# A change to a kernel

A Trainium2 kernel in raw Bass. Each change is traced through the code before it is run; then its result is given, and at the end why.

## The inputs

From the reference program:

~~~python
D_MODEL = 1024
BATCH = 1
SEQ = 256
DEPTH = 2
GRID_W = 64
CTX_LEN = 256
HEAD_DIM = 64
N_HEADS_A = 8
N_KV_A = 2
N_HEADS_B = 8
N_KV_B = 2
N_HEADS_N = 8
BRANCH_WIDTH = 8 * HEAD_DIM
N_BRANCHES = 3
Q_BLOCK = 128
WINDOW = 128
NA_ROWS = 8
NA_COLS = 16
ROPE_THETA = 10000.0
N_EXPERTS = 16
N_GROUPS = 4
EXPERTS_PER_GROUP = N_EXPERTS // N_GROUPS
TOP_K = 2
D_FF_EXPERT = 512
EPS = 1e-6
NEG_INF = -1e30
ATTN_SCALE = HEAD_DIM ** -0.5
IN_SPLITS = (N_HEADS_A * HEAD_DIM, N_KV_A * HEAD_DIM, N_KV_A * HEAD_DIM,
             N_HEADS_B * HEAD_DIM, N_KV_B * HEAD_DIM, N_KV_B * HEAD_DIM,
             N_HEADS_N * HEAD_DIM, N_HEADS_N * HEAD_DIM, N_HEADS_N * HEAD_DIM,
             N_BRANCHES * D_MODEL)
IN_COLS = sum(IN_SPLITS)
IN_OFFSETS = tuple(int(o) for o in np.cumsum(IN_SPLITS)[:-1])
kernel_name = 'hybrid_dit_parallel_attn_moe'
_drawn_inputs = setup_inputs
def setup_inputs(seed: int = 0) -> dict:
    key = jax.random.key(seed)
    ks = jax.random.split(key, 24)
    def nrm(k, shape, s):
        return jax.random.normal(k, shape, jnp.float32) * s
    return {
        'x': nrm(ks[0], (BATCH, SEQ, D_MODEL), 1.0),
        'c': nrm(ks[1], (BATCH, D_MODEL), 1.0),
        'ctx': nrm(ks[2], (BATCH, CTX_LEN, D_MODEL), 1.0),
        'c_ctx': nrm(ks[3], (D_MODEL,), 1.0),
        'w_mod': nrm(ks[4], (DEPTH, D_MODEL, 6 * D_MODEL), 0.5 * D_MODEL ** -0.5),
        'b_mod': nrm(ks[5], (DEPTH, 6 * D_MODEL), 0.02),
        'norm1': 1.0 + nrm(ks[6], (DEPTH, D_MODEL), 0.1),
        'norm2': 1.0 + nrm(ks[7], (DEPTH, D_MODEL), 0.1),
        'w_in': nrm(ks[8], (DEPTH, D_MODEL, IN_COLS), D_MODEL ** -0.5),
        'q_norm_a': 1.0 + nrm(ks[9], (DEPTH, HEAD_DIM), 0.1),
        'k_norm_a': 1.0 + nrm(ks[10], (DEPTH, HEAD_DIM), 0.1),
        'sink_b': nrm(ks[11], (DEPTH, N_HEADS_B), 1.0),
        'rpb_n': nrm(ks[12], (DEPTH, N_HEADS_N, 2 * NA_ROWS - 1, 2 * NA_COLS - 1), 0.5),
        'w_branch': nrm(ks[13], (DEPTH, N_BRANCHES, BRANCH_WIDTH, D_MODEL), BRANCH_WIDTH ** -0.5),
        'w_out': nrm(ks[14], (DEPTH, D_MODEL, D_MODEL), D_MODEL ** -0.5),
        'w_router': nrm(ks[15], (D_MODEL, N_EXPERTS), D_MODEL ** -0.5),
        'router_bias': nrm(ks[16], (N_EXPERTS,), 0.01),
        'w_e_gate': nrm(ks[17], (DEPTH, N_EXPERTS, D_MODEL, D_FF_EXPERT), D_MODEL ** -0.5),
        'w_e_up': nrm(ks[18], (DEPTH, N_EXPERTS, D_MODEL, D_FF_EXPERT), D_MODEL ** -0.5),
        'w_e_down': nrm(ks[19], (DEPTH, N_EXPERTS, D_FF_EXPERT, D_MODEL), D_FF_EXPERT ** -0.5),
        'final_norm': 1.0 + nrm(ks[20], (D_MODEL,), 0.1),
    }
def setup_inputs(seed=0):
    import zlib
    import numpy as np
    out = dict(_drawn_inputs(seed))
    spreads = {}
    factors = {'q_norm_a': 5.666, 'k_norm_a': 3.109, 'sink_b': 8.0}
    for name, (base, spread) in spreads.items():
        noise = np.random.default_rng([zlib.crc32(name.encode()), seed]).standard_normal(out[name].shape)
        drawn = base * np.exp(spread * noise) if base else spread * noise
        out[name] = jnp.asarray(drawn.astype(out[name].dtype))
    for name, factor in factors.items():
        out[name] = (out[name] * factor).astype(out[name].dtype)
    return out
~~~

## The kernel

This version passes the check below. Parts that the changes do not touch are left out, as marked.

~~~python
from contextlib import ExitStack
import concourse.bass as bass
from concourse import mybir
F32 = mybir.dt.float32
F16 = mybir.dt.float16
BF16 = mybir.dt.bfloat16
I32 = mybir.dt.int32
ALU = mybir.AluOpType
ACT = mybir.ActivationFunctionType
AX = mybir.AxisListType.X
P = 128
D = 1024
KD = D // P
L = 2
SEQ, CTX = 256, 256
NT = (SEQ + CTX) // P
NLAT = SEQ // P
DH = 64
H = 8
NB = 3
BW = H * DH
GRID_W = 64
CW = 512
NE = 16
NBIAS = 4
NPROB = 6
HALF = P // 2
HEAVY = (7, 2)
NG = 4
DFF = 512
CAP = P
PASS = NE * CAP
NMOD = 6 * D // CW
RING = (0, 1, 3, 4, 2, 5)
AHEAD = 3
H1_ROWS = (6, 7, 8, 9)
MOD_GAP = 8
MOD_BANK = (0, 1, 2, 3, 0, 1, 2, 3, 0, 1, 2, 3, 0, 4, 5, 0, 4, 5, 3, 4, 0, 1, 2, 3)
SLOTS = 6
UNIT = KD * CW
EPS = 1e-6
NEG = -1e30
A, B, N = range(NB)
Q_COL = (0, 768, 1536)
KV_COL = (512, 1280)
KN_COL, VN_COL, GATE_COL = 2048, 2560, 3072
T_IDENT = 0
T_ROPEC = T_IDENT + P
T_ROPES = T_ROPEC + NLAT * DH
T_IOTA = T_ROPES + NLAT * DH
T_RANK = T_IOTA + P
T_EBASE = T_RANK + NE
T_EPS = T_EBASE + NE
T_COLS = T_EPS + 1
M_BAND = 0
M_COLWIN = M_BAND + NLAT * CW
M_COLS = M_COLWIN + SEQ
H_PRE = 0
H_ONE = H_PRE + P
H_TOK = H_ONE + P
H_COLS = H_TOK + NT
def queries(l):
    return range(NT if l == 0 else NLAT)
def proj_units(l):
    nq = len(queries(l))
    return [("kvab", NT), ("qa", nq), ("qb", nq), ("kn", NT), ("vn", NT), ("qn", nq)]
def proj_jobs(l):
    return [(u, t) for u, n in proj_units(l) for t in range(n)]
def att_pairs(l):
    return [(b, t, j) for b in range(NB) for t in queries(l) for j in range(H // 2)]
def head(b, j, side):
    return 2 * j + side if b == N else 4 * side + j
NAT = [sum(sum(u != "vn" for u, _ in proj_jobs(x)) for x in range(l + 1)) for l in range(L)]
def biased(b, t):
    return b == B or (b == N and t < NLAT)
def merge_jobs(l):
    return [(n, half, t) for n in range(NB) for half in range(2) for t in queries(l)]
def before(jobs, l):
    return sum(len(jobs(x)) for x in range(l))
def full_rows(l, q):
    if q < 2:
        return True
    return q % 2 == 0 if l == 0 else q < 2 + HEAVY[l]
def first_row(l, q):
    return sum(CAP if full_rows(l, i) else HALF for i in range(q))
def fulls(n):
    return sum(full_rows(*divmod(i, NE)) for i in range(n))
def y_stores(l, q):
    return sum(1 if full_rows(*divmod(i, NE)) else 2 for i in range(NE * l + q + 1) if i % 2 == q % 2)
def stored_before(l, q):
    return y_stores(l, q) - (1 if full_rows(l, q) else 2)
def out_jobs(l):
    return [(t, half) for t in queries(l) for half in range(2)]
def plan_units():
# ... lines 95 to 97 left out
    def put(key, slot, dmas):
        order.append((key, slot, last[slot]))
        total[slot] += 16 * dmas
        landed[key] = (slot, total[slot])
        last[slot] = key
    for l in range(L):
        order = []
        names = [("mod", l, j) for j in range(MOD_GAP * l, NMOD)]
        names += [(u, l) for u, _ in proj_units(l)]
        names += [(x, l) for n in range(NB) for x in (f"wb{n}", f"g{n}0", f"g{n}1")] + [("wo0", l), ("wo1", l)]
        if l == 0:
            names += [("mod", 1, j) for j in range(MOD_GAP)]
        first = SLOTS - len(names) % SLOTS if l == 0 else 0
        for i, name in enumerate(names):
# ... lines 112 to 118 left out
def build(nc, t_in, out):
    x, c, ctx_in, c_ctx = t_in["x"], t_in["c"], t_in["ctx"], t_in["c_ctx"]
    sections, landed, held = plan_units()
    mod_d = nc.dram_tensor("mod_d", [L, 2, 6 * D], F32, kind="Internal").ap()
    hs_d = [nc.dram_tensor(f"hs_d{l}", [first_row(l, NE) + (NT - 1) * PASS, D], F32, kind="Internal").ap() for l in range(L)]
    h2_d = [nc.dram_tensor(f"h2_d{l}", [len(queries(l)) * P, D], F32, kind="Internal").ap() for l in range(L)]
    y_d = [nc.dram_tensor(f"y_d{l}", [first_row(l, NE) + (NT - 1) * PASS, D], F32, kind="Internal").ap() for l in range(L)]
    with ExitStack() as es:
        def sb(name, shape, dt=F32):
            return es.enter_context(nc.sbuf_tensor(name + "_sb", shape, dt))
        def sem(name):
            return es.enter_context(nc.semaphore(name))
        ring = sb("ring", [P, SLOTS, KD, CW])
        X = sb("X", [P, NT, D])
        HT = sb("HT", [P, KD, NT * P])
        QR = sb("QR", [P, NB * 4 * NT * P])
        KR = sb("KR", [P, 6 * D])
        MB = sb("MB", [P, 4 * D])
        WK = sb("WK", [P, 2 * D])
        tab = sb("tab", [P, T_COLS])
        tabh = sb("tabh", [P, H_COLS], F16)
        masks = sb("masks", [P, M_COLS], BF16)
        wr = sb("wr", [P, KD, NE])
        gq = sb("gq", [P, 2, DH])
        sink = sb("sink", [P, L, H])
        rbias = sb("rbias", [P, NE])
        ssq = sb("ssq", [P, NT])
        rms = sb("rms", [P, NT])
        rstd = sb("rstd", [P, NT])
        hss = sb("hss", [P, H])
        hrt = sb("hrt", [P, H])
        hrs = sb("hrs", [P, H])
        cT = sb("cT", [P, KD, 2])
        mx = sb("mx", [P, NPROB])
        mx2 = sb("mx2", [P, NPROB])
        nmx = sb("nmx", [P, NPROB])
        psm = sb("psm", [P, NPROB])
        rcp = sb("rcp", [P, NPROB])
        r_m = sb("r_m", [P, NT])
        r_n = sb("r_n", [P, NT])
        r_w = sb("r_w", [P, NT, 2])
        posm = sb("posm", [P, NT, NE])
        selh = sb("selh", [P, NT, NE], F16)
        slot_i = sb("slot_i", [P, 2, NT], I32)
        order = sb("order", [P, NE], I32)
        sp_idx = sb("sp_idx", [P, 1], I32)
        sp_pad = sb("sp_pad", [P, 1])
        cnt = sb("cnt", [P, 1])
        flag = sb("flag", [P, 1], I32)
        bank = [es.enter_context(nc.psum_tensor(f"bank{i}", [P, CW], F32)) for i in range(8)]
        ident = tab[:, T_IDENT:T_IDENT + P]
        WR = [ring[:, s] for s in range(SLOTS)]
        wdown = [ring[:, s].rearrange("p a b -> p (a b)").rearrange("p (k n) -> p k n", k=4) for s in range(SLOTS)]
        qT = [QR[:, b * 4 * NT * P:(b + 1) * 4 * NT * P].rearrange("p (j n) -> p j n", j=4) for b in range(NB)]
        kT = [KR[:, 0:512].rearrange("p (j n) -> p j n", j=1), KR[:, 512:1024].rearrange("p (j n) -> p j n", j=1),
              KR[:, 1024:3072].rearrange("p (j n) -> p j n", j=4)]
        vAB = KR[:, 3072:4096].rearrange("p (t b n) -> p t b n", t=NT, b=2)
        vN = KR[:, 4096:6144].rearrange("p (t n) -> p t n", t=NT)
        Y = KR[:, 0:4096].rearrange("p (t n) -> p t n", t=NT)
        gout = KR[:, 4096:6144].rearrange("p (s n) -> p s n", s=2)
        modb = MB[:, :].rearrange("p (s a n) -> p s a n", s=2, a=2)
        r_sc, r_sel, r_key, r_o1, r_o2, r_pos = (
            MB[:, NT * NE * i:NT * NE * (i + 1)].rearrange("p (t e) -> p t e", t=NT) for i in range(6))
        r_o12 = MB[:, NT * NE * 3:NT * NE * 5].rearrange("p (k t e) -> p k t e", k=2, t=NT)
        r_pair = MB[:, 512:512 + NT * NG * 6].rearrange("p (g k) -> p g k", k=6)
        r_g, r_gk = (MB[:, 640 + NT * NG * i:640 + NT * NG * (i + 1)].rearrange("p (t g) -> p t g", t=NT)
                     for i in range(2))
        r_num, r_base, r_light, r_move, r_row, r_rank = (MB[:, 1024 + NE * i:1040 + NE * i] for i in range(6))
        r_more = MB[:, 1280:1280 + NE * NE].rearrange("p (a b) -> p a b", a=NE)
        r_two = MB[:, 1536:1536 + 2 * NT * NE].rearrange("p (k t e) -> p k t e", k=2, t=NT)
        slotf = MB[:, 704:704 + 2 * NT].rearrange("p (k t) -> p k t", k=2)
        nat = [MB[:, 512 * i:512 * i + 512] for i in range(2)]
        hn_a, rope1, rope2, hsq = (MB[:, 512 * i:512 * i + 512] for i in range(2, 6))
        sbank = [bank[0], bank[1], bank[2], bank[7]]
        bias = [WK[:, SEQ * i:SEQ * i + SEQ] for i in range(NBIAS)]
        probs = [MB[:, 520 * i:520 * i + CW + 1] for i in range(NPROB)]
        hn = [WK[:, D * i:D * i + D] for i in range(2)]
        PT = [WK[:, 1024 + 512 * i:1536 + 512 * i].rearrange("p (k q) -> p k q", k=4) for i in range(2)]
        sg = [WK[:, 512 * i:512 * i + 512] for i in range(2)]
        wtmp = [WK[:, 1024 + 512 * i:1536 + 512 * i] for i in range(2)]
        junk = [[MB[:, D * t:D * t + D] for t in range(NT)],
                [WK[:, D * (t % 2):D * (t % 2) + D] for t in range(NT)],
                [QR[:, 4 * D:5 * D], QR[:, 5 * D:6 * D], KR[:, 0:D], KR[:, D:2 * D]]]
        bmod = [QR[0:2, CW * j:CW * j + CW] for j in range(NMOD)] +\
               [QR[0:2, 4 * D + CW * j:4 * D + CW * j + CW] for j in range(4)] +\
               [KR[0:2, CW * j:CW * j + CW] for j in range(4)] + [WK[0:2, CW * j:CW * j + CW] for j in range(4)]
        nrow = [[KR[0:2, 2 * D:3 * D], KR[0:2, 0:D]], [KR[0:2, 2 * D:3 * D]] * 2]
        mrow = [KR[0:2, c0:c0 + CW] for c0 in (3 * D, 3 * D + CW, D, D + CW)]
        crow = X[0:2, 3, :]
        h2n = [QR[:, D * t:D * t + D] for t in range(NT)]
        hg = [QR[:, D * i:D * i + D] for i in range(2)]
        hgT = [QR[:, 2 * D + D * i:3 * D + D * i].rearrange("p (k n) -> p k n", k=KD) for i in range(2)]
        esg = QR[:, 4096:4608]
        ea = QR[:, 4608:5120]
        eaT = QR[:, 5120:5632].rearrange("p (k n) -> p k n", k=4)
        yd = [KR[:, D * i:D * i + D] for i in range(2)]
        sp_oh = QR[:, 5632:5632 + NT * 64].bitcast(F16).rearrange("p (t n) -> p t n", t=NT)
        HTf = HT[:, :, :].rearrange("p a b -> p (a b)")
        ygat = [[W[:, D * (2 * i + k):D * (2 * i + k) + D] for k in range(2)] for W in (HTf, QR) for i in range(2)]
        w_in_slot = [sem(f"w_in_slot{s}") for s in range(SLOTS)]
        tab_in = sem("tab_in")
        const_in = sem("const_in")
        x_in = sem("x_in")
        c_in = sem("c_in")
        bmod_in = [sem(f"bmod_in{l}") for l in range(L)]
        gq_in = sem("gq_in")
        cT_mm = sem("cT_mm")
        cT_ready = sem("cT_ready")
        mod_mm = sem("mod_mm")
        mod_row = sem("mod_row")
        mod_store = [sem(f"mod_store{i}") for i in range(4)]
        modb_in = sem("modb_in")
        gout_in = sem("gout_in")
        sq_done = sem("sq_done")
        rms_done = sem("rms_done")
        dve_step = sem("dve_step")
        hn_ready = sem("hn_ready")
        h_tr = sem("h_tr")
        h_copied = sem("h_copied")
        h2_store = [sem(f"h2_store{i}") for i in range(2)]
        proj_mm = sem("proj_mm")
        hsq_done = sem("hsq_done")
        hms_done = sem("hms_done")
        hrt_done = sem("hrt_done")
        v_used = sem("v_used")
        nat_ready = sem("nat_ready")
        nat_tr = sem("nat_tr")
        nat_copied = sem("nat_copied")
        qk_mm = sem("qk_mm")
        bias_in = [sem(f"bias_in{i}") for i in range(NBIAS)]
        bias_ready = sem("bias_ready")
        nm_ready = sem("nm_ready")
        exp_done = sem("exp_done")
        p_norm = sem("p_norm")
        pt_tr = sem("pt_tr")
        pt_copied = sem("pt_copied")
        pv_mm = sem("pv_mm")
        o_copied = sem("o_copied")
        gate_mm = sem("gate_mm")
        branch_mm = sem("branch_mm")
        sig_ready = sem("sig_ready")
        merged = sem("merged")
        y_tr = sem("y_tr")
        y_copied = sem("y_copied")
        out_mm = sem("out_mm")
        x_att = sem("x_att")
        router_mm = sem("router_mm")
        score_ready = sem("score_ready")
        sel_ready = sem("sel_ready")
        pos_mm = sem("pos_mm")
        slot_ready = sem("slot_ready")
        order_ready = sem("order_ready")
        rows_put = sem("rows_put")
        rows_set = sem("rows_set")
        flag_ready = sem("flag_ready")
        hg_in = [sem(f"hg_in{i}") for i in range(2)]
        hg_tr = sem("hg_tr")
# ... lines 276 to 292 left out
        def releases(key):
            if key[0] == "mod":
                return mod_mm, 2 * (NMOD * key[1] + key[2] + 1)
            if key[0] == "expert":
                _, l, s = key
# ... lines 298 to 315 left out
        def _(eng):
# ... lines 317 to 344 left out
            def expert_source(l, e, j):
                w = t_in[("w_e_gate", "w_e_up", "w_e_down")[j]]
                w = w[l, e] if isinstance(e, int) else w[l, bass.ds(e, 1)].rearrange("o k n -> (o k) n")
                return w.rearrange("(k p) n -> p k n", p=P)
            def load_expert(l, q, e, j):
                slot = 3 * (q % 2) + j
                if q < 2:
                    eng.wait_ge(*releases(held[l, slot][0]))
                else:
                    n = NE * l + q - 1
                    eng.wait_ge((eg_mm, eu_mm, ed_mm)[j], n * (2 if j == 2 else 1))
                dst = wdown[slot] if j == 2 else WR[slot]
                eng.dma_start(dst, expert_source(l, e, j)).then_inc(w_in_slot[slot], 16)
            def load_bias(l, n):
                t, h = divmod(n, H)
                for half in range(2):
                    r = 2 * t + half
                    dst = bias[n % NBIAS][GRID_W * half:GRID_W * half + GRID_W].rearrange("c (i k) -> c i k", i=4)
                    eng.dma_start(dst, t_in["rpb"][l, h, 7 - r:11 - r].rearrange("i c k -> c i k"))\
                        .then_inc(bias_in[n % NBIAS], 16)
            def load_biases(l):
                pairs = att_pairs(l)
                first = before(att_pairs, l) + pairs.index((N, 0, 0))
                eng.wait_ge(nat_copied, NAT[l])
                for n in range(NLAT * H):
                    if n >= NBIAS:
                        eng.wait_ge(nm_ready, 2 * first + n - NBIAS + 1)
                    load_bias(l, n)
            for l in range(L):
                for i, (key, slot, prev) in enumerate(sections[l]):
                    if prev == ("wb0", l):
                        load_biases(l)
                    if l == 0 and i == 1:
                        eng.wait_ge(c_in, 32)
                        eng.wait_ge(tab_in, 16)
                    if l == 0 and AHEAD <= i < NMOD:
                        eng.wait_ge(mod_mm, 2 * (i - AHEAD + 1))
                    if key == ("qa", 1):
                        for t in range(NT):
                            eng.wait_ge(ygat_in[t], 32)
                    load(key, slot, prev)
                for q, j in ((0, 0), (0, 1), (1, 0), (1, 1), (0, 2)):
                    load_expert(l, q, q, j)
                eng.wait_ge(order_ready, l + 1)
                here = 1
                for q in range(2, NE):
                    e = eng.value_load(order[0:1, q:q + 1], min_val=0, max_val=NE - 1)
                    load_expert(l, q, e, 0)
                    load_expert(l, q, e, 1)
                    load_expert(l, q - 1, here, 2)
                    here = e
                load_expert(l, NE - 1, here, 2)
                eng.wait_ge(flag_ready, l + 1)
                most = eng.value_load(flag[0:1, 0:1], min_val=0, max_val=NT * P)
                with eng.If(most > CAP):
                    q = sp[l]
                    for i in range(2):
                        eng.wait_ge(y_out[i], 16 * y_stores(l, NE - 2 + i))
                    with eng.Fori(0, NT - 1) as r:
                        with eng.Fori(0, NE) as e:
                            n = r * NE + e
                            eng.wait_ge(q["onehot"], n + 1)
                            for j in range(3):
                                dst = wdown[2] if j == 2 else WR[j]
                                eng.dma_start(dst, expert_source(l, e, j)).then_inc(q["w_in"], 16)
                    eng.wait_ge(q["w_in"], 48 * NE * (NT - 1))
                    eng.wait_ge(q["stored"], 16 * NE * (NT - 1))
        @block.gpsimd
        def _(eng):
            dma = eng.dma_start
            def load_bmod(l, dst, first):
                n = dst.shape[-1]
                dma(dst, t_in["b_mod"][l, CW * first:CW * first + n].unsqueeze(0).broadcast_to([2, n]))\
                    .then_inc(bmod_in[l], 16)
            def load_norm(l, i):
                dma(nrow[l][i], t_in[("norm1", "norm2")[i]][l].unsqueeze(0).broadcast_to([2, D]))\
                    .then_inc(bmod_in[l], 16)
            def store_mod(l, j):
                i = NMOD * l + j
                eng.wait_ge(mod_row, i + 1)
                dma(mod_d[l, :, CW * j:CW * j + CW], mrow[i % (2 if l else 4)]).then_inc(mod_store[i % 4], 16)
            def mod_stored(count):
                for i in range(4):
                    eng.wait_ge(mod_store[i], 4 * count)
            def load_modb(l, first):
                for s in range(2):
                    for a, part in ((0, first + 1), (1, first)):
                        dma(modb[:, s, a], mod_d[l, s, part * D:(part + 1) * D].unsqueeze(0).broadcast_to([P, D]))\
                            .then_inc(modb_in, 16)
            load_bmod(0, QR[0:2, 0:6 * D], 0)
            load_norm(0, 0)
            load_norm(0, 1)
            for j in range(NMOD):
                store_mod(0, j)
                if j == 3:
                    mod_stored(4)
                    eng.wait_ge(sq_done, NT)
                    load_modb(0, 0)
            dma(masks[:, :], t_in["masks"]).then_inc(const_in, 16)
            dma(tabh[:, :], t_in["tabh"]).then_inc(const_in, 16)
            dma(sink[:, :, :], t_in["sink_b"].unsqueeze(0).broadcast_to([P, L, H])).then_inc(const_in, 16)
            dma(rbias[:, :], t_in["router_bias"].unsqueeze(0).broadcast_to([P, NE])).then_inc(const_in, 16)
            dma(wr[:, :, :], t_in["w_router"].rearrange("(k p) e -> p k e", p=P)).then_inc(const_in, 16)
            def load_gout(l, part):
                for s in range(2):
                    dma(gout[:, s], mod_d[l, s, part * D:(part + 1) * D].unsqueeze(0).broadcast_to([P, D]))\
                        .then_inc(gout_in, 16)
            for l in range(L):
                nq = len(queries(l))
                M0, M = before(att_pairs, l), len(att_pairs(l))
                for i, name in enumerate(("q_norm_a", "k_norm_a")):
                    dma(gq[:, i], t_in[name][l].unsqueeze(0).broadcast_to([P, DH])).then_inc(gq_in, 16)
                if l == 0:
                    eng.wait_ge(const_in, 80)
                eng.wait_ge(nat_copied, NAT[l])
                some = t_in["x"][:, 0:HALF].broadcast_to([first_row(l, NE) // HALF, HALF, D])
                dma(hs_d[l][0:first_row(l, NE)].rearrange("(c p) d -> c p d", p=HALF), some).then_inc(rows_set, 16)
                for n in range(NLAT * H):
                    i = n % NBIAS
                    eng.wait_ge(bias_in[i], 32 * ((l * NLAT * H + n) // NBIAS + 1))
                    eng.tensor_tensor(bias[i], bias[i], masks[:, M_COLWIN:M_COLWIN + SEQ],
                                      ALU.add).then_inc(bias_ready, 1)
                eng.wait_ge(pv_mm, M0 + M)
                mod_stored(NMOD * (l + 1))
                load_gout(l, 2)
                load_modb(l, 3)
                if l == 0:
                    eng.wait_ge(y_tr, nq)
                    load_bmod(1, QR[0:2, 4 * D:6 * D], 0)
                    load_bmod(1, KR[0:2, 0:2 * D], 4)
                    load_norm(1, 0)
                for t in range(nq):
                    eng.wait_ge(hn_ready, NT * (2 * l + 1) + t + 1)
                    dma(h2_d[l][P * t:P * t + P], h2n[t]).then_inc(h2_store[t % 2], 16)
                eng.wait_ge(x_att, before(out_jobs, l) + 2 * nq)
                load_gout(l, 5)
                if l == 0:
                    store_mod(1, 0)
                for i in range(2):
                    eng.wait_ge(h2_store[i], 8 * (NT * l + nq))
                eng.wait_ge(rows_set, 16 * (l + 1))
                eng.wait_ge(slot_ready, l + 1)
                for t in range(nq):
                    for k in range(2):
                        eng.indirect_dma_start(hs_d[l], bass.IndirectOffsetOnAxis(ap=slot_i[:, k, t:t + 1], axis=0),
                                               h2n[t], None).then_inc(rows_put, 16)
                eng.wait_ge(rows_put, 32 * (NT * l + nq))
                def load_rows(q):
                    n = NE * l + q
                    rows = CAP if full_rows(l, q) else HALF
                    if n >= 2:
                        eng.wait_ge(hg_tr, n - 1)
                    dma(hg[q % 2][0:rows], hs_d[l][first_row(l, q):first_row(l, q) + rows]).then_inc(hg_in[q % 2], 16)
                load_rows(0)
                load_rows(1)
                if l == 0:
                    for j in range(1, 5):
                        store_mod(1, j)
                    load_norm(1, 1)
                    for j in range(5, MOD_GAP):
                        store_mod(1, j)
                    eng.wait_ge(flag_ready, 1)
                    load_bmod(1, WK[0:2, 0:2 * D], MOD_GAP)
                    load_modb(1, 0)
                for q in range(NE):
                    if q + 2 < NE:
                        load_rows(q + 2)
                    n = NE * l + q
                    eng.wait_ge(yd_lo, n + 1)
                    eng.wait_ge(yd_hi, fulls(n + 1))
                    if full_rows(l, q):
                        dma(y_d[l][first_row(l, q):first_row(l, q) + CAP], yd[q % 2]).then_inc(y_out[q % 2], 16)
                    else:
                        for half in range(2):
                            rows = slice(first_row(l, q), first_row(l, q) + HALF)
                            dma(y_d[l][rows, CW * half:CW * half + CW],
                                yd[q % 2][HALF * half:HALF * half + HALF, 0:CW]).then_inc(y_out[q % 2], 16)
                for i in range(2):
                    eng.wait_ge(y_out[i], 16 * y_stores(l, NE - 2 + i))
                def gather_outputs(table):
                    for t in range(nq):
                        for k in range(2):
                            eng.indirect_dma_start(ygat[t][k], None, table,
                                                   bass.IndirectOffsetOnAxis(ap=slot_i[:, k, t:t + 1], axis=0))\
                                .then_inc(ygat_in[t], 16)
                eng.wait_ge(flag_ready, l + 1)
                most = eng.value_load(flag[0:1, 0:1], min_val=0, max_val=NT * P)
                with eng.If(most > CAP):
                    q = sp[l]
                    with eng.Fori(0, NT - 1) as r:
                        with eng.Fori(0, NE) as e:
                            n = r * NE + e
                            eng.wait_ge(q["idx"], n + 1)
                            eng.tensor_tensor(sp_pad[:, :], rbias[:, 0:1], rbias[:, 0:1], ALU.add).then_inc(q["pad"], 1)
                            eng.indirect_dma_start(hg[0], None, h2_d[l],
                                                   bass.IndirectOffsetOnAxis(ap=sp_idx[:, 0:1], axis=0))\
                                .then_inc(q["rows_in"], 16)
                            eng.wait_ge(q["pad"], n + 1)
                            eng.wait_ge(q["y"], n + 1)
                            row = r * PASS + e * CAP + first_row(l, NE)
                            dma(y_d[l][bass.ds(row, CAP)], yd[0]).then_inc(q["stored"], 16)
                            eng.wait_ge(q["stored"], 16 * (n + 1))
                    gather_outputs(y_d[l])
                with eng.If(most <= CAP):
                    gather_outputs(y_d[l][0:first_row(l, NE)])
                if l == 0:
                    for j in range(MOD_GAP, NMOD):
                        store_mod(1, j)
            dma(modb[:, 0, 0], t_in["final_norm"].unsqueeze(0).broadcast_to([P, D])).then_inc(const_in, 16)
            for t in range(NLAT):
                eng.wait_ge(hn_ready, NT * 3 + NLAT + t + 1)
                dma(out[0, P * t:P * t + P], hn[t % 2]).then_inc(out_store, 16)
            eng.wait_ge(out_store, 16 * NLAT)
        @block.scalar
        def _(eng):
            act = eng.activation
            eng.dma_start(crow[0:1], c).then_inc(c_in, 16)
            eng.dma_start(crow[1:2], c_ctx.unsqueeze(0)).then_inc(c_in, 16)
            eng.dma_start(tab[:, :], t_in["tab"]).then_inc(tab_in, 16)
            eng.wait_ge(cT_mm, 1)
            act(cT[:, :, :].rearrange("p k s -> p (k s)"), bank[7][:, 0:2 * KD], ACT.Silu).then_inc(cT_ready, 1)
            for t in range(NLAT):
                eng.dma_start(X[:, t], x[0, P * t:P * t + P]).then_inc(x_in, 16)
            for t in range(NLAT):
                eng.dma_start(X[:, NLAT + t], ctx_in[0, P * t:P * t + P]).then_inc(x_in, 16)
            n_norm = 0
            def norm_root(t, squares):
                nonlocal n_norm
                act(squares[t], X[:, t], ACT.Square, accum_out=ssq[:, t:t + 1]).then_inc(sq_done, 1)
                n_norm += 1
                eng.wait_ge(sq_done, n_norm)
                act(rms[:, t:t + 1], ssq[:, t:t + 1], ACT.Sqrt, bias=tab[:, T_EPS:T_EPS + 1], scale=1.0 / D)\
                    .then_inc(rms_done, 1)
            def copy_h(n, t):
                eng.wait_ge(h_tr, n + 1)
                for g in range(2):
                    src = bank[4 + 2 * (t % 2) + g][:, :].rearrange("p (k q) -> p k q", k=4)
                    act(HT[:, 4 * g:4 * g + 4, P * t:P * t + P], src, ACT.Copy).then_inc(h_copied, 1)
            n_sq = 0
            n_nat = 0
            n_v = 0
            for l in range(L):
                nq = len(queries(l))
                if l == 0:
                    eng.wait_ge(tab_in, 16)
                    eng.wait_ge(x_in, 16 * NT)
                for t in range(NT):
                    if l:
                        eng.wait_ge(x_moe, t + 1)
                    norm_root(t, junk[2 * l])
                    if l and t:
                        copy_h(NT * 2 * l + t - 1, t - 1)
                for t in range(NT - 1 if l else 0, NT):
                    copy_h(NT * 2 * l + t, t)
                for i in range(4):
                    eng.wait_ge(mod_store[i], 4 * NMOD * (l + 1))
                jobs = proj_jobs(l)
                late = []
                def copy_nat(u, t):
                    nonlocal n_nat
                    eng.wait_ge(nat_tr, n_nat + 1)
                    src = bank[4 + n_nat % 2][:, :].rearrange("p (j q) -> p j q", j=4)
                    cols = slice(P * t, P * t + P)
                    if u == "kvab":
                        dst = KR[:, 0:1024].rearrange("p (j n) -> p j n", j=2)[:, :, cols]
                        act(dst, src[:, 0:2], ACT.Copy).then_inc(nat_copied, 1)
                    else:
                        dst = kT[N] if u == "kn" else qT["abn".index(u[1])]
                        act(dst[:, :, cols], src, ACT.Copy).then_inc(nat_copied, 1)
                    n_nat += 1
# ... lines 615 to 683 left out
                for t in range(nq):
                    eng.wait_ge(y_tr, (NT * l) + t + 1)
                    for g in range(2):
                        src = bank[4 + 2 * (t % 2) + g][:, :].rearrange("p (k q) -> p k q", k=4)
                        act(HT[:, 4 * g:4 * g + 4, P * t:P * t + P], src, ACT.Copy).then_inc(y_copied, 1)
                for t in range(nq):
                    eng.wait_ge(x_att, before(out_jobs, l) + 2 * (t + 1))
# ... lines 691 to 697 left out
                def copy_hgT(q):
                    n = NE * l + q
                    eng.wait_ge(hg_tr, n + 1)
                    if n >= 2:
                        eng.wait_ge(eu_mm, n - 1)
                    if full_rows(l, q):
                        for g in range(2):
                            src = bank[6 + g][:, :].rearrange("p (k q) -> p k q", k=4)
                            act(hgT[q % 2][:, 4 * g:4 * g + 4], src, ACT.Copy).then_inc(hgT_copied, 1)
                    else:
                        src = bank[6][:, :].rearrange("p (k q) -> p k q", k=KD)
                        act(hgT[q % 2][:, :, 0:HALF], src, ACT.Copy).then_inc(hgT_copied, 1)
                def silu(q):
                    n = NE * l + q
                    eng.wait_ge(eg_mm, n + 1)
                    if n:
                        eng.wait_ge(ea_ready, n)
                    if full_rows(l, q):
                        act(esg, bank[0][:, :], ACT.Silu).then_inc(silu_done, 1)
                    else:
                        act(esg[0:HALF], bank[0][HALF:P, :], ACT.Silu).then_inc(silu_done, 1)
                def store_hi(q):
                    n = NE * l + q
                    if full_rows(l, q):
                        eng.wait_ge(ed_mm, 2 * n + 2)
                        if n >= 2:
                            eng.wait_ge(y_out[q % 2], 16 * stored_before(l, q))
                        act(yd[q % 2][:, CW:D], bank[5][:, :], ACT.Copy).then_inc(yd_hi, 1)
                copy_hgT(0)
                silu(0)
                copy_hgT(1)
                for q in range(1, NE):
                    silu(q)
                    if q + 1 < NE:
                        copy_hgT(q + 1)
                    store_hi(q - 1)
                store_hi(NE - 1)
                eng.wait_ge(flag_ready, l + 1)
                most = eng.value_load(flag[0:1, 0:1], min_val=0, max_val=NT * P)
                with eng.If(most > CAP):
                    q = sp[l]
                    for i in range(2):
                        eng.wait_ge(y_out[i], 16 * y_stores(l, NE - 2 + i))
                    with eng.Fori(0, (NT - 1) * NE) as n:
                        eng.wait_ge(q["hg_tr"], n + 1)
                        for g in range(2):
                            src = bank[6 + g][:, :].rearrange("p (k q) -> p k q", k=4)
                            act(hgT[0][:, 4 * g:4 * g + 4], src, ACT.Copy).then_inc(q["hgT"], 1)
                        eng.wait_ge(q["up_mm"], n + 1)
                        act(esg, bank[0][:, :], ACT.Silu).then_inc(q["silu"], 1)
            for t in range(NLAT):
                eng.wait_ge(x_moe, NT + t + 1)
                norm_root(t, junk[2])
        @block.vector
        def _(eng):
            tt, ts, stt = eng.tensor_tensor, eng.tensor_scalar, eng.scalar_tensor_tensor
            steps = [0]
            def link(ins):
                ins.then_inc(dve_step, 1)
                steps[0] += 1
                eng.wait_ge(dve_step, steps[0])
            def mod_rows(i):
                l, j = divmod(i, NMOD)
                if j == 0:
                    eng.wait_ge(bmod_in[l], 16 * 3)
                if i == NMOD + MOD_GAP:
                    eng.wait_ge(bmod_in[l], 16 * 5)
                eng.wait_ge(mod_mm, 2 * (i + 1))
                n = 2 if l else 4
                if i >= n:
                    eng.wait_ge(mod_store[(i - n) % 4], 16 * ((i - n) // 4 + 1))
                row, b = mrow[i % n], bmod[i]
                made = [bank[MOD_BANK[i]][HALF * side:HALF * side + 2, :] for side in range(2)]
                part, half = divmod(j, 2)
                link(tt(row, made[1], b, ALU.add))
                if part in (1, 4):
                    link(tt(row, row, made[0], ALU.add))
                    stt(row, row, 1.0, nrow[l][part // 4][:, CW * half:CW * half + CW], ALU.add, ALU.mult)\
                        .then_inc(mod_row, 1)
                else:
                    tt(row, row, made[0], ALU.add).then_inc(mod_row, 1)
            n_hn = 0
            n_norm = 0
            def inverse_root(t):
                nonlocal n_norm
                n_norm += 1
                eng.wait_ge(rms_done, n_norm)
                link(eng.reciprocal(rstd[:, t:t + 1], rms[:, t:t + 1]))
            def modulated(t, dst):
                nonlocal n_hn
                s = 0 if t < NLAT else 1
                inverse_root(t)
                if n_hn >= 2:
                    eng.wait_ge(h_tr, n_hn - 1)
                link(stt(dst, X[:, t], rstd[:, t:t + 1], modb[:, s, 0], ALU.mult, ALU.mult))
                tt(dst, dst, modb[:, s, 1], ALU.add).then_inc(hn_ready, 1)
                n_hn += 1
            n_hsq, n_nat = 0, 0
            for i in range(NMOD):
                mod_rows(i)
                if i in H1_ROWS:
                    t = H1_ROWS.index(i)
                    if t == 0:
                        eng.wait_ge(modb_in, 64)
                    modulated(t, hn[t % 2])
            eng.wait_ge(tab_in, 16)
            for l in range(L):
                nq = len(queries(l))
                eng.wait_ge(gq_in, 32 * (l + 1))
                def heads(v, k):
                    return v.rearrange("p (h d) -> p h d", h=k)
                def normed(pb, k, gain, scale_in_root):
                    nonlocal n_hsq
                    eng.wait_ge(hsq_done, n_hsq + 1)
                    link(eng.tensor_reduce(hss[:, 0:k], heads(hsq[:, 0:k * DH], k), AX, ALU.add))
                    if scale_in_root:
                        ts(hss[:, 0:k], hss[:, 0:k], DH * EPS, None, ALU.add).then_inc(hms_done, 1)
                    else:
                        ts(hss[:, 0:k], hss[:, 0:k], 1.0 / DH, EPS, ALU.mult, ALU.add).then_inc(hms_done, 1)
                    n_hsq += 1
                    eng.wait_ge(hrt_done, n_hsq)
                    link(eng.reciprocal(hrs[:, 0:k], hrt[:, 0:k]))
                    o = heads(hn_a[:, 0:k * DH], k)
                    link(tt(o, heads(pb, k), hrs[:, 0:k].unsqueeze(2).broadcast_to([P, k, DH]), ALU.mult))
                    return o, gq[:, gain].unsqueeze(1).broadcast_to([P, k, DH])
                def rotate(v, k, t, dst, view):
                    r1, r2 = rope1[:, 0:k * DH], rope2[:, 0:k * DH]
                    cos = tab[:, T_ROPEC + DH * t:T_ROPEC + DH * t + DH].unsqueeze(1).broadcast_to([P, k, DH])
                    tt(heads(r1, k), heads(v, k), cos, ALU.mult)
                    v5 = v.rearrange("p (h a x i) -> p h a x i", a=2, x=2, i=16)
                    o5 = r2.rearrange("p (h a x i) -> p h a x i", a=2, x=2, i=16)
                    for xx in range(2):
                        c0 = T_ROPES + DH * t + 32 * xx
                        sin = tab[:, c0:c0 + 32].rearrange("p (a i) -> p a i", a=2).unsqueeze(1)\
                            .broadcast_to([P, k, 2, 16])
                        ins = tt(o5[:, :, :, xx], v5[:, :, :, 1 - xx], sin, ALU.mult)
                    link(ins)
                    return tt(view(dst, False), view(r1, True), view(r2, True), ALU.add)
                def pair_view(v, source):
                    if source:
                        return v.rearrange("p (g j d) -> p g j d", g=2, j=4)
                    return v.rearrange("p (j g d) -> p g j d", g=2, j=4)
                def same_view(v, source):
                    return v
# ... lines 842 to 953 left out
                def bc(v, k):
                    return v.unsqueeze(2).broadcast_to([P, nq, k])
                R = [P, nq, NE]
# ... lines 957 to 974 left out
                def per_group(v):
                    return v.rearrange("p t g -> p (t g)").unsqueeze(2).broadcast_to([P, nq * NG, NG])
# ... lines 977 to 988 left out
                if l == 0:
                    mod_rows(NMOD)
                def per_expert(v):
                    return v.unsqueeze(1).broadcast_to(R)
# ... lines 993 to 1053 left out
                if l == 0:
                    for i in range(1, MOD_GAP):
                        mod_rows(NMOD + i)
                def gated(q):
                    n = NE * l + q
                    eng.wait_ge(silu_done, n + 1)
                    eng.wait_ge(eu_mm, n + 1)
                    if n:
                        eng.wait_ge(ea_tr, n)
                    if full_rows(l, q):
                        tt(ea, esg, bank[1][:, :], ALU.mult).then_inc(ea_ready, 1)
                    else:
                        tt(ea[0:HALF], esg[0:HALF], bank[0][0:HALF, :], ALU.mult).then_inc(ea_ready, 1)
                def store_lo(q):
                    n = NE * l + q
                    eng.wait_ge(ed_mm, 2 * n + (1 if full_rows(l, q) else 2))
                    if n >= 2:
                        eng.wait_ge(y_out[q % 2], 16 * stored_before(l, q))
                    eng.tensor_copy(yd[q % 2][:, 0:CW], bank[4][:, :]).then_inc(yd_lo, 1)
                def copy_eaT(q):
                    n = NE * l + q
                    rows = P if full_rows(l, q) else HALF
                    eng.wait_ge(ea_tr, n + 1)
                    eng.tensor_copy(eaT[:, :, 0:rows], bank[2][:, 0:4 * rows].rearrange("p (k q) -> p k q", k=4))\
                        .then_inc(eaT_copied, 1)
# ... lines 1079 to 1111 left out
                def add_experts(t):
                    eng.wait_ge(ygat_in[t], 32 * (l + 1))
                    y0, y1 = ygat[t]
                    link(ts(y0, y0, r_w[:, t, 0:1], None, ALU.mult))
                    link(stt(y0, y1, r_w[:, t, 1:2], y0, ALU.mult, ALU.add))
                    link(tt(y0, y0, gout[:, 0 if t < NLAT else 1], ALU.mult))
                    tt(X[:, t], X[:, t], y0, ALU.add).then_inc(x_moe, 1)
                    eng.wait_ge(x_moe, NT * l + t + 1)
                if l == 0:
                    for t in range(NT):
                        if t < 2:
                            mod_rows(NMOD + MOD_GAP + t)
                        add_experts(t)
                        if t == 1:
# ... lines 1126 to 1128 left out
                        if t == 1:
                            mod_rows(2 * NMOD - 2)
                            mod_rows(2 * NMOD - 1)
                    modulated(NT - 1, hn[(NT - 1) % 2])
                else:
# ... lines 1134 to 1140 left out
        def _(eng):
            mm = eng.matmul
            def arrived(key):
                slot, n = landed[key]
                eng.wait_ge(w_in_slot[slot], n)
                return slot
# ... lines 1147 to 1154 left out
            def transposes(src, dst, count):
                for k in range(count):
                    ins = mm(dst[:, P * k:P * k + P], src[:, P * k:P * k + P], ident,
                             start=True, stop=True, is_transpose=True)
                return ins
            def transpose_h(t, src=hn):
                nonlocal n_h
                eng.wait_ge(hn_ready, n_h + 1)
                if n_h >= 2 and t >= 2:
                    eng.wait_ge(h_copied, 2 * (n_h - 1))
                for g in range(2):
                    ins = transposes(src[t % len(src)][:, CW * g:CW * g + CW], bank[4 + 2 * (t % 2) + g], 4)
                ins.then_inc(h_tr, 1)
                n_h += 1
            def modulation(i):
                slot, use = arrived(("mod", *divmod(i, NMOD))), MOD_BANK[i]
                before_it = [k for k in range(i) if MOD_BANK[k] == use]
                if before_it:
                    eng.wait_ge(mod_row, before_it[-1] + 1)
                for k in range(KD // 2):
                    for side in range(2):
                        ins = mm(bank[use][HALF * side:HALF * side + 2, :], cT[:, KD // 2 * side + k, :],
                                 WR[slot][:, KD // 2 * side + k], start=(k == 0), stop=(k == KD // 2 - 1))
                        if k == KD // 2 - 1:
                            ins.then_inc(mod_mm, 1)
            for i in range(NMOD):
                modulation(i)
                if i - 2 in H1_ROWS:
                    transpose_h(H1_ROWS.index(i - 2))
            for t in range(NT):
                if H1_ROWS[t] + 2 >= NMOD:
                    transpose_h(t)
            n_nat, n_v, n_all_att = 0, 0, 0
            for l in range(L):
# ... lines 1189 to 1195 left out
                def transpose_nat(u):
                    nonlocal n_nat
                    eng.wait_ge(nat_ready, n_nat + 1)
                    if n_nat - n_nat0 >= 2:
                        eng.wait_ge(nat_copied, n_nat - 1)
                    transposes(nat[n_nat % 2], bank[4 + n_nat % 2], 2 if u == "kvab" else 4).then_inc(nat_tr, 1)
                    n_nat += 1
                for j, (u, t) in enumerate(jobs):
                    slot = arrived((u, l))
                    if j < NT:
# ... lines 1206 to 1210 left out
                        eng.wait_ge(h_copied, 2 * (NT * 2 * l + t + 1))
                        eng.wait_ge(mod_row, NMOD * (l + 1) - 3 + j)
                    if j >= 4:
                        past = jobs[:j - 3]
# ... lines 1215 to 1218 left out
                    for k in range(KD):
                        ins = mm(bank[j % 4][:, :], HT[:, k, P * t:P * t + P], WR[slot][:, k],
                                 start=(k == 0), stop=(k == KD - 1))
                    ins.then_inc(proj_mm, 1)
# ... lines 1223 to 1274 left out
                for i, (n, half, t) in enumerate(merge_jobs(l)):
# ... lines 1276 to 1279 left out
                    for k in range(KD):
                        ins = mm(bank[i % 2][:, :], HT[:, k, P * t:P * t + P], WR[wg][:, k],
                                 start=(k == 0), stop=(k == KD - 1))
                    ins.then_inc(gate_mm, 1)
# ... lines 1284 to 1294 left out
                def router(t):
                    eng.wait_ge(h_copied, 2 * (NT * (2 * l + 1) + t + 1))
                    for k in range(KD):
                        ins = mm(bank[3][:, NE * t:NE * t + NE], HT[:, k, P * t:P * t + P], wr[:, k],
                                 start=(k == 0), stop=(k == KD - 1))
                    return ins
                for i, (t, half) in enumerate(out_jobs(l)):
# ... lines 1302 to 1305 left out
                    for k in range(KD):
                        ins = mm(bank[i % 3][:, :], HT[:, k, P * t:P * t + P], WR[slot][:, k],
                                 start=(k == 0), stop=(k == KD - 1))
                    ins.then_inc(out_mm, 1)
# ... lines 1310 to 1319 left out
                if l == 0:
                    modulation(NMOD)
                eng.wait_ge(sel_ready, l + 1)
                ones = tabh[:, H_ONE:H_ONE + P]
# ... lines 1324 to 1330 left out
                if l == 0:
                    for i in range(1, MOD_GAP):
                        modulation(NMOD + i)
                base = {s: held[l, s][1] for s in range(SLOTS)}
                def copies(n):
                    return n + fulls(n)
                def rows_of(src, q, dst, count):
                    if full_rows(l, q):
                        return transposes(src, dst, count)
                    for k in range(count):
                        ins = mm(dst[:, HALF * k:HALF * k + HALF], src[0:HALF, P * k:P * k + P],
                                 ident[0:HALF, 0:HALF], start=True, stop=True, is_transpose=True)
                    return ins
                def transpose_rows(q):
                    n = NE * l + q
                    eng.wait_ge(hg_in[q % 2], 16 * (n // 2 + 1))
                    if n:
                        eng.wait_ge(hgT_copied, copies(n))
                    if full_rows(l, q):
                        for g in range(2):
                            ins = transposes(hg[q % 2][:, CW * g:CW * g + CW], bank[6 + g], 4)
                    else:
                        ins = rows_of(hg[q % 2], q, bank[6], KD)
                    ins.then_inc(hg_tr, 1)
                def weights(q, j):
                    slot = 3 * (q % 2) + j
                    eng.wait_ge(w_in_slot[slot], base[slot] + 16 * (q // 2 + 1))
                    return slot
# ... lines 1359 to 1406 left out
                def transpose_a(q):
                    n = NE * l + q
                    eng.wait_ge(ea_ready, n + 1)
                    if n:
                        eng.wait_ge(eaT_copied, n)
                    rows_of(ea, q, bank[2], 4).then_inc(ea_tr, 1)
# ... lines 1413 to 1454 left out
                if l == 0:
                    eng.wait_ge(eaT_copied, NE)
                    for j in range(MOD_GAP, NMOD):
                        modulation(NMOD + j)
def tables():
    import numpy as np
# ... lines 1461 to 1479 left out
    masks[:, M_COLWIN:M_COLWIN + SEQ] = np.tile(win, (1, 4))
# ... lines 1481 to 1489 left out
def kernel(**inputs):
# ... lines 1491 to 1499 left out
    t_in = {k: nc.dram_tensor(k, v.shape, mybir.dt.from_np(v.dtype), kind="ExternalInput").ap()
            for k, v in arrays.items()}
    out = nc.dram_tensor("out", (1, SEQ, D), F32, kind="ExternalOutput").ap()
# ... lines 1503 to 1505 left out
~~~

## The check

Each version is built for the chip and then run in the instruction-level simulator with its race detector on. The run must end, and the outputs must be finite and agree with the reference within bounds. A version can fail by a data race, a semaphore race, a deadlock, NaN or inf, wrong values, a read of memory that it has not written, or a refusal by the build. The simulator fills memory that was never written with NaN and refuses most reads of bytes that still belong to an earlier tile. The race detector takes semaphore waits and drains, with what follows from them, as order. Queue order serves between TensorE's matmuls and transposes, except in the row-tile case below; on another engine it does not order a compute instruction's write after an earlier compute instruction's read, whatever the distance. It also counts as data races, when nothing orders them, two engines on one PSUM bank and 32-partition quadrant, reads included; two matmuls from different row tiles of one tiling mode into one bank and quadrant; and two Pool instructions in which different Q7 cores both read or both write the same 16 partitions, the cores being counted from each operand's start partition. A wait on an engine's compute instruction covers its earlier compute instructions. Most reads of SBUF or PSUM bytes last written under another tensor's name are refused, padding included.

## Change 1, to the kernel above

~~~diff
--- before.py
+++ after.py
@@ -204,6 +204,7 @@
                [KR[0:2, CW * j:CW * j + CW] for j in range(4)] + [WK[0:2, CW * j:CW * j + CW] for j in range(4)]
         nrow = [[KR[0:2, 2 * D:3 * D], KR[0:2, 0:D]], [KR[0:2, 2 * D:3 * D]] * 2]
         mrow = [KR[0:2, c0:c0 + CW] for c0 in (3 * D, 3 * D + CW, D, D + CW)]
+        mrow1 = [HT[0:2, j, :] for j in range(MOD_GAP)] + [mrow[j % 2] for j in range(MOD_GAP, NMOD)]
         crow = X[0:2, 3, :]
         h2n = [QR[:, D * t:D * t + D] for t in range(NT)]
         hg = [QR[:, D * i:D * i + D] for i in range(2)]
@@ -422,7 +423,7 @@
             def store_mod(l, j):
                 i = NMOD * l + j
                 eng.wait_ge(mod_row, i + 1)
-                dma(mod_d[l, :, CW * j:CW * j + CW], mrow[i % (2 if l else 4)]).then_inc(mod_store[i % 4], 16)
+                dma(mod_d[l, :, CW * j:CW * j + CW], mrow1[j] if l else mrow[j % 4]).then_inc(mod_store[i % 4], 16)
             def mod_stored(count):
                 for i in range(4):
                     eng.wait_ge(mod_store[i], 4 * count)
@@ -505,10 +506,12 @@
                         store_mod(1, j)
                     eng.wait_ge(flag_ready, 1)
                     load_bmod(1, WK[0:2, 0:2 * D], MOD_GAP)
+                    mod_stored(NMOD + 4)
                     load_modb(1, 0)
+                load_rows(2)
                 for q in range(NE):
-                    if q + 2 < NE:
-                        load_rows(q + 2)
+                    if q + 3 < NE:
+                        load_rows(q + 3)
                     n = NE * l + q
                     eng.wait_ge(yd_lo, n + 1)
                     eng.wait_ge(yd_hi, fulls(n + 1))
@@ -527,6 +530,8 @@
                             eng.indirect_dma_start(ygat[t][k], None, table,
                                                    bass.IndirectOffsetOnAxis(ap=slot_i[:, k, t:t + 1], axis=0))\
                                 .then_inc(ygat_in[t], 16)
+                if l == 0:
+                    mod_stored(NMOD + MOD_GAP)
                 eng.wait_ge(flag_ready, l + 1)
                 most = eng.value_load(flag[0:1, 0:1], min_val=0, max_val=NT * P)
                 with eng.If(most > CAP):
@@ -763,10 +768,10 @@
                 if i == NMOD + MOD_GAP:
                     eng.wait_ge(bmod_in[l], 16 * 5)
                 eng.wait_ge(mod_mm, 2 * (i + 1))
-                n = 2 if l else 4
-                if i >= n:
-                    eng.wait_ge(mod_store[(i - n) % 4], 16 * ((i - n) // 4 + 1))
-                row, b = mrow[i % n], bmod[i]
+                last_use = i - 4 if l == 0 else i - 2 if j >= MOD_GAP + 2 else -1
+                if last_use >= 0:
+                    eng.wait_ge(mod_store[last_use % 4], 16 * (last_use // 4 + 1))
+                row, b = mrow1[j] if l else mrow[j % 4], bmod[i]
                 made = [bank[MOD_BANK[i]][HALF * side:HALF * side + 2, :] for side in range(2)]
                 part, half = divmod(j, 2)
                 link(tt(row, made[1], b, ALU.add))
~~~

### Trace

1. Hunks in order.
 - (a) New `mrow1`: rows j 0..7 at `HT[0:2, j, :]`, rows 8..11 on `mrow[0]` and `mrow[1]` (KR columns 3D..4D).
 - (b) `store_mod` reads from `mrow1[j]` in layer 1; the semaphore stays `mod_store[i % 4]`.
 - (c) Pool: `mod_stored(NMOD + 4)` before `load_modb(1, 0)`; `load_rows(2)` moves before the loop, and the loop loads `q + 3`.
 - (d) Pool: `mod_stored(NMOD + MOD_GAP)` before the gathers into `ygat`, in layer 0.
 - (e) Vector `mod_rows`: layer 1 waits on `mod_store` only for j >= 10.

2. Shapes. NMOD = 6*1024/512 = 12, MOD_GAP = 8, so layer 1 is i = 12..23. HT is [128, 8, 512], so `HT[0:2, j, :]` is [2, 512], the same as an old `mrow` entry. It is SBUF at partition 0, like `bmod` and `nrow`. The bank operand of the first add may start at partition 64, but it is in PSUM, not a second SBUF input. The operands are legal.

3. Can the Vector write to HT meet the router's reads of HT? `mod_rows(12)` waits `mod_mm` >= 26, which `modulation(12)` gives. On TensorE that call follows the out jobs, and MATMULs complete in program order. The router matmuls' exact calls are partly left out, but `modulation(NMOD)` follows that section, and Vector reaches `mod_rows(NMOD)` after the score work that consumes the router's results. ScalarE's `copy_h` writes are covered through the router's own `h_copied` wait. That access is ordered.

4. Can the gathers overwrite rows still being stored? `ygat[0]` and `ygat[1]` cover HTf 0..4095, which holds all eight rows. Before the gathers, `mod_stored(20)` waits for 80 on each semaphore. The stores issued by then are 12 + 8 = 20, five per semaphore, 5*16 = 80. That is the full total, so every store has landed. Closed by that line.

5. Rows 8..11. Row 20 writes KR 3D without a `mod_store` wait; layer 1's earlier rows no longer sit there, and layer 0's stores ended before the attention (`mod_stored(NMOD * (l + 1))`, 48 on each). Y's last reader there is TensorE, before `modulation(12)`. Row 22 waits `mod_store[0]` >= 96: store 20 is the sixth on semaphore 0, and stores up to the fifth were collected by the 80. Row 23 does the same on semaphore 1 with store 21. Both are exact.

6. `load_rows`. At q = 0 the Pool queue loads 3, waiting `hg_tr` >= 2 (rows 1 transposed) before it overwrites `hg[1]`. At q = 6 it loads 9, waiting `hg_tr` >= 8. The last load is at q = 12, rows 15, with `hg_tr` >= 14. In layer 1 the first moved load is n = 18, waiting 17. The buffer reuse is protected in each case, and since the transposer of q+1 has itself waited on `hg_in`, two loads never share one `hg_in` semaphore in flight.

7. Can the earlier load lock up? Loading q+3 needs the transpose of q+1, before store q is issued. That transpose needs the copy of q. On ScalarE, `copy_hgT(q)` follows `silu(q-1)` and `store_hi(q-3)`; the latter waits for output store q-5. For `down`, partly left out, a wait on the copies of the previous result would reach back only to store q-3. Stores up to q-1 have been issued by then. The printed lines show no cycle.

8. Next, `mod_stored(NMOD + 4)`: `mod_store[i]` >= 4*16 = 64. Semaphore 0 takes stores 0, 4, 8 (total 48), then 12 (to 64), then 16 (to 80). When the Pool queue reaches this wait, `for j in range(5, MOD_GAP)` has already issued stores 17, 18 and 19, and 16 went before them. So each semaphore has had five stores issued, while the wait asks for the count of four.

9. Does any line make store 12 finish before store 16 is issued? In the old code, row 16's path had `eng.wait_ge(mod_store[(i - n) % 4], ...)` with n = 2: row 14 waited for store 12, row 15 for store 13, row 16 for store 14, row 17 for store 15. Store 16 waits `mod_row` >= 17 and was thus issued after store 12 had landed. Now `last_use` is -1 for j 0..9, so rows 12..19 wait for no store. What remains in `mod_rows` is `bmod_in`, `mod_mm` and `dve_step`; `modulation` waits on weights and on `mod_row`. None of these is raised by a store.

10. Could other Pool waits cover it? Between stores 12 and 16 stand waits on `h2_store`, `rows_set`, `slot_ready`, `rows_put` and `hg_tr`. These are raised by other DMAs or by engines, none by store 12 itself; whether one covers it is left open. For semaphore 1, stores 13 and 17 have only `mod_row` waits, store 14..16 and `load_norm(1, 1)` between them. "DMA: Bandwidth & Descriptors" says that DMAs through one queue are not ordered in completion, and that with two in flight on one semaphore the later one's early increments can fill the earlier one's count. So 64 can be reached with part of store 13 and part of store 17.

11. The later `flag_ready` wait concerns Vector's work only; it does not collect stores either. In time the stores are probably long done, but nothing orders stores 13 and 17 for a detector.

12. Consequence. The wait at 64 can be met by different increments, which is likely a semaphore race on all four semaphores. `load_modb(1, 0)` then reads `mod_d[1]` parts 0 and 1, rows 0..3, which are stores 12..15. The read rests on that wait, so a DRAM race follows in its wake.

13. Are the neighbouring counts the same sort? `h2_store`, `bmod_in` (48, then 80), `const_in` and the final `mod_store` 96 wait for all that was issued, and `y_out` has each later result's store, or pair of stores, behind a wait for the earlier result's. Only the wait for 64 is a partial count over stores in flight.

14. Weighing. The HT placement, the reuse before the gathers, the KR rows and the three-ahead loads are ordered. The removed Vector waits were what kept the stores on one semaphore in sequence, and the new wait for a partial count depends on that sequence. The wait comes before the read of `mod_d`, so the forecast is a semaphore race met at `mod_stored(NMOD + 4)`, with the data race on `mod_d` second.

Verdict before the run: it fails with a semaphore race (chance of passing: 10 in 100).

### Result

The version failed with a semaphore race.

~~~text
SemaphoreRace: Pool (I-1111) waits for semaphore $118 mod_store1 >= 64, which can be met by Pool (I-1092) (incremented it to 64) and also by Pool (I-1101) (incremented it to 80): on hardware the wait may pass after either.
~~~

## Trying a fix

Steps 8 to 10 found this fault. `mod_store1 >= 64` is the wait of `mod_stored(NMOD + 4)`: the increment to 64 belongs to store 13 and the one to 80 to store 17, both in flight since the `mod_store` waits of rows 12 to 19 were removed. The wait needs the full count.

~~~diff
--- before.py
+++ after.py
@@ -507,5 +507,5 @@
                     eng.wait_ge(flag_ready, 1)
                     load_bmod(1, WK[0:2, 0:2 * D], MOD_GAP)
-                    mod_stored(NMOD + 4)
+                    mod_stored(NMOD + MOD_GAP)
                     load_modb(1, 0)
                 load_rows(2)
~~~

Stores 12 to 19 are all issued before this wait, two on each semaphore, so 48 + 32 = 80 is the whole amount and no other increment can fill it. The wait needs only DMA completions, so it brings no cycle. It also covers stores 12 to 15 before `load_modb(1, 0)` reads them. The later wait for 80 becomes redundant. The main risk is a second fault in the rows in HT or the loads three ahead; their printed waits seem sufficient. Chance of passing: 88 in 100.

The patched version passed the check.

The run confirms that waiting for all eight layer 1 stores issued by then removes the semaphore race, and that no second fault shows; the patched version was not run on a chip. This cures the fault. `load_modb(1, 0)` reads stores 12 to 15 but now also waits for 16 to 19, so that overlap is given up. The equal wait before the gathers could go as redundant.

## Why change 1 failed

The rule comes from the message and from the Trainium skill's "DMA: Bandwidth & Descriptors": a count is a sound wait only if one set of increments can meet it, and two DMAs in flight on one semaphore can fill each other's count. Before the change, row 15 waited for store 13 through `eng.wait_ge(mod_store[(i - n) % 4], ...)`, so store 17 was issued only after 13 had landed.

A chip is exposed too: the DMA engines finish independently, so the partial count can include increments of store 17 while part of 13 is missing, and `load_modb(1, 0)` may read stale `mod_d`.

The trace in hindsight. Steps 8 to 10 decided it.

Step 5 cites the wrong line for "ended before the attention (`mod_stored(NMOD * (l + 1))`": that Pool line follows `eng.wait_ge(pv_mm, M0 + M)`. The earlier wait is ScalarE's `eng.wait_ge(mod_store[i], 4 * NMOD * (l + 1))`, 48 in layer 0.

Step 10 wrongly lists `hg_tr` between stores 12 and 16: `load_rows(0)` and `load_rows(1)` have n = 0 and 1, and the wait needs n >= 2.

Step 12's "on all four semaphores" is wrong: semaphore 0 is waited first, and the message names `mod_store1`. The `mod_d` race was not reported; the patched version's wait covers that read as well. Steps 3 and 7 partly rested on left-out lines.

To carry over. When a change removes the waits that kept DMAs on a shared semaphore one after another, recount every wait on it: the count must take in all increments issued by then, or each increment beyond it must be ordered after the wait or after the increments that it counts.
